# A change to a kernel

A Trainium2 kernel in Tile. Each change is traced through the code before it is run; then its result is given, and at the end why.

## The inputs

From the reference program:

~~~python
D_MODEL = 2048
BATCH = 1
SEQ = 256
DEPTH = 2
CHUNK = 64
Q_BLOCK = 128
N_MIXERS = 2
N_A = (DEPTH + 1) // 2
N_B = DEPTH // 2
SB_HEADS = 16
SB_HEAD_DIM = D_MODEL // SB_HEADS
SB_IN = 3 * SB_HEADS * SB_HEAD_DIM
DSA_HEADS = 16
DSA_KV_HEADS = 4
DSA_GROUP = DSA_HEADS // DSA_KV_HEADS
DSA_HEAD_DIM = D_MODEL // DSA_HEADS
IDX_HEADS = 16
IDX_HEAD_DIM = 64
IDX_TOPK_MAX = 256
DSA_SIZES = (DSA_HEADS * DSA_HEAD_DIM,
             DSA_KV_HEADS * DSA_HEAD_DIM,
             DSA_KV_HEADS * DSA_HEAD_DIM,
             IDX_HEADS * IDX_HEAD_DIM,
             IDX_HEAD_DIM,
             IDX_HEADS)
DSA_IN = sum(DSA_SIZES)
REL_BUCKETS = 32
REL_MAX_DIST = 128
D_FF = 4 * D_MODEL
RMS_EPS = 1e-6
kernel_name = "hybrid_stickbreak_dsa_streaming_trunk"
_drawn_inputs = setup_inputs
def setup_inputs(seed: int = 0) -> dict:
    key = jax.random.key(seed)
    ks = jax.random.split(key, 13)
    f32 = jnp.float32
    d_in = D_MODEL ** -0.5
    return {
        "x": jax.random.normal(ks[0], (BATCH, SEQ, D_MODEL), f32),
        "norm_mix": 1.0 + 0.02 * jax.random.normal(ks[1], (DEPTH, D_MODEL), f32),
        "w_in_a": jax.random.normal(ks[2], (N_A, D_MODEL, SB_IN), f32) * d_in,
        "w_out_a": jax.random.normal(ks[3], (N_A, SB_HEADS * SB_HEAD_DIM, D_MODEL), f32) * (SB_HEADS * SB_HEAD_DIM) ** -0.5,
        "w_in_b": jax.random.normal(ks[4], (N_B, D_MODEL, DSA_IN), f32) * d_in,
        "w_out_b": jax.random.normal(ks[5], (N_B, DSA_HEADS * DSA_HEAD_DIM, D_MODEL), f32) * (DSA_HEADS * DSA_HEAD_DIM) ** -0.5,
        "q_norm_b": 1.0 + 0.02 * jax.random.normal(ks[6], (N_B, DSA_HEAD_DIM), f32),
        "k_norm_b": 1.0 + 0.02 * jax.random.normal(ks[7], (N_B, DSA_HEAD_DIM), f32),
        "rel_bias": 0.5 * jax.random.normal(ks[8], (DSA_HEADS, REL_BUCKETS), f32),
        "norm_mlp": 1.0 + 0.02 * jax.random.normal(ks[9], (DEPTH, D_MODEL), f32),
        "w_up": jax.random.normal(ks[10], (DEPTH, D_MODEL, D_FF), f32) * d_in,
        "w_down": jax.random.normal(ks[11], (DEPTH, D_FF, D_MODEL), f32) * D_FF ** -0.5,
    }
def setup_inputs(seed=0):
    import zlib
    import numpy as np
    out = dict(_drawn_inputs(seed))
    spreads = {}
    factors = {'q_norm_b': 8.0, 'k_norm_b': 8.0}
    for name, (base, spread) in spreads.items():
        noise = np.random.default_rng([zlib.crc32(name.encode()), seed]).standard_normal(out[name].shape)
        drawn = base * np.exp(spread * noise) if base else spread * noise
        out[name] = __import__('jax').numpy.asarray(drawn.astype(out[name].dtype))
    for name, factor in factors.items():
        out[name] = (out[name] * factor).astype(out[name].dtype)
    return out
~~~

## The kernel

This version passes the check below. Parts that the changes do not touch are left out, as marked.

~~~python
from contextlib import ExitStack
import concourse.bass as bass
import concourse.tile as tile
from concourse import mybir
from concourse.masks import make_identity
from concourse._compat import with_exitstack
F32 = mybir.dt.float32
F32R = mybir.dt.float32r
BF16 = mybir.dt.bfloat16
AF = mybir.ActivationFunctionType
OP = mybir.AluOpType
AX = mybir.AxisListType
PSUM = bass.MemoryType.PSUM
P = 128
D = 2048
S = 256
KT = D // P
HEADS = 16
KV = 4
GRP = HEADS // KV
IDX_D = 64
FF = 4 * D
CHUNK = 64
TOPK = 64
EPS = 1e-6
SCALE = P ** -0.5
NEG = -1e38
TAKEN = -3e38
OFF = -1e30
BUCKET_FROM = list(range(8)) + [8, 12, 16, 23, 32, 46, 64, 91]
REL = 383
STEPS = ((3, 5, 9, 11), (3, 5, 9, 11))
WT = 1024
KB = WT // 512
KA = WT // 256
QB = KT // KB
QA = KT // KA
RAW = 5
LEAD = 2
PINNED = 16
HK = KT // 2
LASTF = 5
SPANS = {24: (11, 6), 32: (15, 8)}
RAWS = {"wraw": RAW, "sraw": 2}
BANK = 128
SHIFT = 8
class Raw:
    def __init__(self, src, a, b, tag="wraw"):
        self.src, self.a, self.b, self.tag, self.last, self.ap = src, a, b, tag, None, None
class Item:
    def __init__(self, raws, a, b, mm, moving=False, source=None):
        self.raws, self.a, self.b, self.mm, self.moving, self.post = raws, a, b, mm, moving, []
        self.source = source or (lambda: raws[0].ap)
def plain(src, a, b, mm, moving=False):
    return Item([Raw(src, a, b)], a, b, mm, moving)
@with_exitstack
def trunk(ctx, tc, x, norm_mix, w_in_a, w_out_a, w_in_b, w_out_b, q_norm_b, k_norm_b, rel_bias,
          norm_mlp, w_up, w_down, out):
    nc = tc.nc
    x, out = x[0], out[0]
    w_in_a, w_out_a, w_in_b, w_out_b = w_in_a[0], w_out_a[0], w_in_b[0], w_out_b[0]
    consts = ctx.enter_context(tc.tile_pool(name="consts", bufs=1))
    wpool = ctx.enter_context(tc.tile_pool(name="wpool", bufs=3))
    tmp = ctx.enter_context(tc.tile_pool(name="tmp", bufs=2))
    accp = ctx.enter_context(tc.tile_pool(name="accp", bufs=3, space=PSUM))
    auxp = ctx.enter_context(tc.tile_pool(name="auxp", bufs=2, space=PSUM))
    drp = ctx.enter_context(tc.tile_pool(name="drp", bufs=1, space=bass.MemoryType.DRAM))
    opening = tc.tile_pool(name="opening", bufs=1, reuse_waits="tile")
    early = opening.__enter__()
    act, dve, pool, pe = nc.scalar, nc.vector, nc.gpsimd, nc.tensor
    pinned = [True]
    def pin(ins):
        if pinned[0]:
            tc.keep_in_program_order(ins)
    def copy(o, i, scale=1.0):
        pin(act.activation(o, i, AF.Copy, scale=scale))
    consts.tile([P, 96], F32, name="pad")
    tmp.tile([P, 24], F32, name="pad", bufs=1)
    graw = early.tile([98, P], F32, name="graw")
    nc.scalar.dma_start(graw[0:32, :], norm_mix.rearrange("l (k p) -> (l k) p", p=P))
    act.preload_act_table_set("natural_log_exp_and_others")
    ident = consts.tile([P, P], F32, name="ident")
    make_identity(nc, ident)
    onesf = early.tile([P, P], F32, name="onesf")
    pool.memset(onesf, 1.0)
    tri = early.tile([P, P], F32R, name="tri")
    trif = early.tile([P, P], F32, name="trif")
    pool.affine_select(out=trif, in_=onesf, pattern=[[-1, P]], compare_op=OP.is_ge, fill=0.0,
                       base=0, channel_multiplier=1)
    dve.tensor_copy(tri, trif)
    ones = early.tile([P, P], F32R, name="ones")
    dve.tensor_copy(ones, onesf)
    xs = consts.tile([P, 2, D], F32, name="xs")
    xT = consts.tile([P, KT, 2, S], F32R, name="xT")
    ss = consts.tile([P, 2, 4], F32, name="ss")
    rs = consts.tile([P, 2], F32, name="rs")
    gains = consts.tile([P, 98], F32, name="gains")
    wide = {}
    def load_x(lo, hi):
        pin(nc.sync.dma_start(xs[:, :, lo:hi], x[:, lo:hi].rearrange("(t p) d -> p t d", p=P)))
    def turn_gains(lo, hi):
        ps = auxp.tile([P, 512], F32, name="aux")
        pin(pe.transpose(ps[:, lo:hi], graw[lo:hi, :], ident[lo:hi, lo:hi]))
        pin(dve.tensor_copy(gains[:, lo:hi], ps[:, lo:hi]))
    def more_gains():
        pin(nc.sync.dma_start(graw[64:96, :], norm_mlp.rearrange("l (k p) -> (l k) p", p=P)))
        pin(nc.sync.dma_start(graw[96:97, :], q_norm_b))
        pin(nc.sync.dma_start(graw[97:98, :], k_norm_b))
    def prep(c, col, squares=True, halves=(0, 1)):
        block = [xs[:, t, c * 512:(c + 1) * 512] for t in range(2)]
        if col >= 64:
            for t in range(2):
                even = tmp.tile([P, 2, S], F32, name="jc").rearrange("p a b -> p (a b)")
                copy(even, block[t], scale=rs[:, t:t + 1])
                block[t] = even
        for h in halves:
            ps = auxp.tile([P, 2, S], F32, name="aux")
            for j in range(2):
                kt = 4 * c + 2 * h + j
                ks = slice((2 * h + j) * P, (2 * h + j + 1) * P)
                for t in range(2):
                    pin(pe.transpose(ps[:, j, t * P:(t + 1) * P], block[t][:, ks], ident))
            for j in range(2):
                kt = 4 * c + 2 * h + j
                g = gains[:, col + kt:col + kt + 1]
                copy(xT[:, kt, 0, :], ps[:, j, :], scale=g)
                pin(dve.scalar_tensor_tensor(xT[:, kt, 1, :], ps[:, j, :], g,
                                             xT[:, kt, 0, :].bitcast(F32), op0=OP.mult,
                                             op1=OP.subtract))
        if squares:
            for t in range(2):
                square(c, t)
    def square(c, t):
        junk = tmp.tile([P, 512], BF16, name="junk", bufs=1)
        pin(act.activation(junk, xs[:, t, c * 512:(c + 1) * 512], AF.Square,
                           accum_out=ss[:, t, c:c + 1]))
    def rsqrt(o, m, n):
        y = tmp.tile([P, 8], F32, name="rs_y")
        z = tmp.tile([P, 8], F32, name="rs_z")
        act.activation(y[:, :n], m, AF.Ln)
        act.activation(y[:, :n], y[:, :n], AF.Exp, scale=-0.5)
        dve.tensor_mul(z[:, :n], y[:, :n], y[:, :n])
        dve.tensor_mul(z[:, :n], z[:, :n], m)
        dve.tensor_scalar(z[:, :n], z[:, :n], -0.5, 1.5, op0=OP.mult, op1=OP.add)
        dve.tensor_mul(o, y[:, :n], z[:, :n])
    def row_scale():
        m = tmp.tile([P, 2], F32, name="rs_m")
        dve.tensor_reduce(m, ss, axis=AX.X, op=OP.add)
        dve.tensor_scalar(m, m, 1.0 / D, EPS, op0=OP.mult, op1=OP.add)
        rsqrt(rs, m, 2)
    def row_scale_wide():
        ps = auxp.tile([P, 512], F32, name="aux")
        for t in range(2):
            pe.transpose(ps[:, t * P:(t + 1) * P], rs[:, t:t + 1].to_broadcast([P, P]), ident)
        dve.tensor_copy(wide["RS"], ps[:, :S])
    accs = {}
    def rows(w, r0, nr, c0, ncol):
        return w[r0:r0 + nr, c0:c0 + ncol].rearrange("(a p) c -> p a c", p=P)
    def tokens_out(items, key, w, r0, c0, lhs, q, done, n=KT, apart=False):
        def mm(wh, wl):
            if q == 0 and apart:
                accs[key] = [auxp.tile([P, 512], F32, name="aux") for _ in range(2)]
            elif q == 0:
                acc = accp.tile([P, 2, 512], F32, name="acc")
                accs[key] = [acc[:, t, :] for t in range(2)]
            acc = accs[key]
            for t in range(2):
                for j in range(KB):
                    k = KB * q + j
                    ts = slice(t * P, (t + 1) * P)
                    pin(pe.matmul(acc[t], lhs(k, 0, ts), wh[:, j, :], start=(k == 0), stop=False))
                    pin(pe.matmul(acc[t], lhs(k, 0, ts), wl[:, j, :], start=False, stop=False))
                    pin(pe.matmul(acc[t], lhs(k, 1, ts), wh[:, j, :], start=False,
                                  stop=(k == n - 1)))
        it = plain(rows(w, r0 + KB * P * q, KB * P, c0, 512), KB, 512, mm, True)
        if q == n // KB - 1:
            it.post.append(lambda: done(accs.pop(key)))
        items.append(it)
    def of(x):
        return lambda k, part, ts: x()[:, k, part, ts]
    def feats_out(items, key, w, c0, q, done):
        def mm(wh, wl):
            if q == 0:
                accs[key] = accp.tile([P, 2, 512], F32, name="acc")
            acc = accs[key]
            for j in range(KA):
                k = KA * q + j
                for m in range(2):
                    ms = slice(m * P, (m + 1) * P)
                    pe.matmul(acc[:, m, :], wh[:, j, ms], xT[:, k, :, :], start=(k == 0), stop=False)
                    pe.matmul(acc[:, m, 0:S], wl[:, j, ms], xT[:, k, 0, :], start=False,
                              stop=(k == KT - 1))
        it = plain(rows(w, KA * P * q, KA * P, c0, 256), KA, 256, mm)
        if q == QA - 1:
            it.post.append(lambda: done(accs.pop(key)))
        items.append(it)
    def joined(acc):
        c = tmp.tile([P, 2, S], F32, name="jc")
        u = tmp.tile([P, 2, S], F32, name="ju")
        copy(c, acc[:, :, S:])
        dve.tensor_add(u, acc[:, :, :S], c)
        return u
    def add_residual(c, next_col, acc, scale=None):
        for t in range(2):
            xc = xs[:, t, c * 512:(c + 1) * 512]
            if scale is None:
                dve.tensor_add(xc, acc[t], xc)
            else:
                dve.scalar_tensor_tensor(xc, acc[t], scale[:, t:t + 1], xc,
                                         op0=OP.mult, op1=OP.add)
        if next_col is not None:
            prep(c, next_col)
    def side_by_side(n, parts, m=2, late=0):
        return ([(g, q) for q in range(parts - late) for g in range(m)]
                + [(g, q) for g in range(m) for q in range(parts - late, parts)]
                + [(g, q) for g in range(m, n) for q in range(parts)])
    def out_proj(items, w, L, next_col, m):
        for g, q in side_by_side(4, QB, m, 2):
            tokens_out(items, ("wo", g), w, 0, 512 * g, of(L), q,
                       lambda acc, g=g: add_residual(g, next_col, acc))
    def mlp(l, next_col):
        sec = {}
        def begin(pl):
            sec["pool"] = pl
            sec["xS"] = pl.tile([P, 4, HK, 2, P], F32R, name="xS", bufs=1)
        def stats():
            back = tmp.tile([P, 2], F32, name="back")
            dve.reciprocal(back, rs)
            row_scale()
            sec["rs2"] = tmp.tile([P, 2], F32, name="rs2")
            dve.tensor_mul(sec["rs2"], rs, back)
            dve.tensor_mul(sec["rs2"], sec["rs2"], sec["rs2"])
        def temp(name="t2", bufs=4):
            return sec["pool"].tile([P, WT], F32, name=name, bufs=bufs)
        def whole(b, half):
            t = sec["a", half] = temp().rearrange("p (k t) -> p k t", k=4)
            ks = slice(HK * half + 4 * b, HK * half + 4 * b + 4)
            dve.tensor_add(t, xT[:, ks, 0, :].bitcast(F32), xT[:, ks, 1, :].bitcast(F32))
        def mixed(b, n):
            a11, a21 = sec["a", 0][:, :, :P], sec["a", 0][:, :, P:]
            a12, a22 = sec["a", 1][:, :, :P], sec["a", 1][:, :, P:]
            if n % 2 == 0:
                sec["d", n // 2] = temp().rearrange("p (n k t) -> p n k t", n=2, k=4)
            d = lambda m: sec["d", m // 2][:, m % 2]
            if n == 0:
                dve.tensor_sub(d(0), a21, a22)
            elif n == 1:
                dve.tensor_sub(d(1), d(0), a11)
            elif n == 2:
                dve.tensor_sub(d(2), a11, a21)
            else:
                dve.tensor_add(d(3), a12, d(1))
        def parted(b, m):
            d, x = sec["d", m], sec["xS"][:, 2 * m:2 * m + 2, 4 * b:4 * b + 4]
            for n in range(2):
                copy(x[:, n, :, 0, :], d[:, n])
            for n in range(2):
                dve.tensor_sub(x[:, n, :, 1, :], d[:, n], x[:, n, :, 0, :].bitcast(F32))
        def forms():
            out = []
            for b in range(2):
                out += [lambda b=b: whole(b, 0), lambda b=b: whole(b, 1)]
                out += [lambda b=b, n=n: mixed(b, n) for n in range(4)]
                out += [lambda b=b: parted(b, 0), lambda b=b: parted(b, 1)]
            return out
        def up_done(h, s, acc):
            u = joined(acc)
            dve.scalar_tensor_tensor(u, u, 0.0, u, op0=OP.max, op1=OP.mult)
            hi = h()[:, 2 * s:2 * s + 2, 0, :]
            copy(hi, u)
            dve.tensor_sub(h()[:, 2 * s:2 * s + 2, 1, :], u, hi.bitcast(F32))
        def h_tile(f, kind):
            if (f, kind) not in sec:
                n = {"hS": HK, "hR": 4}[kind]
                sec[f, kind] = sec["pool"].tile([P, n, 2, S], F32R, name=kind, bufs=2 if kind == "hS" else 1)
            return sec[f, kind]
        def up(f, kind, c0, n, m=0):
            its = []
            for s, q in side_by_side(n, QA, m) if m else [(s, q) for s in range(n) for q in range(QA)]:
                feats_out(its, ("up", f, s), w_up[l], c0 + 256 * s, q,
                          lambda acc, s=s: up_done(lambda: h_tile(f, kind), s, acc))
            return its
        def seven(f, c0):
            g, w = {}, w_up[l]
            quarter = lambda k, t: lambda kt, part: xT[:, HK * k + kt, part, t * P:(t + 1) * P]
            summed = lambda n: lambda kt, part: sec["xS"][:, n, kt, part, :]
            def block(k, n, s, tag):
                return Raw(rows(w, 1024 * k + 256 * s, 256, c0 + 512 * n, 512), KB, 512, tag)
            def item(raws, bank, x, s, source, opens=True):
                def mm(wh, wl):
                    acc = bank()
                    on = dict(skip_group_check=not opens)
                    for j in range(KB):
                        k = KB * s + j
                        pe.matmul(acc, x(k, 0), wh[:, j, :], start=opens and k == 0, stop=False, **on)
                        pe.matmul(acc, x(k, 0), wl[:, j, :], start=False, stop=False, **on)
                        pe.matmul(acc, x(k, 1), wh[:, j, :], start=False, stop=k == HK - 1, **on)
                return Item(raws, KB, 512, mm, True, source)
            def pair(n):
                def bank():
                    if "pair" not in g:
                        g["pair"] = accp.tile([P, 2, 512], F32, name="acc")
                    return g["pair"][:, n, :]
                return bank
            def single(name):
                def bank():
                    if name not in g:
                        g[name] = auxp.tile([P, 512], F32, name="aux")
                    return g[name]
                return bank
            first, second = [], []
            for s in range(HK // KB):
                b11, b12 = block(0, 0, s, "wraw"), block(0, 1, s, "sraw")
                b21, b22 = block(1, 0, s, "sraw"), block(1, 1, s, "sraw")
                def sums(s=s, b11=b11, b12=b12, b22=b22):
                    t = g["t", s] = temp().rearrange("p (a b) -> p a b", a=KB)
                    dve.tensor_add(b11.ap, b11.ap, b12.ap)
                    dve.tensor_add(b12.ap, b12.ap, b22.ap)
                    dve.tensor_add(t, b11.ap, b22.ap)
                    return b12.ap
                def last_sum(s=s, b21=b21):
                    dve.tensor_add(b21.ap, g["t", s], b21.ap)
                    return b21.ap
                first += [item([b11], pair(0), quarter(0, 0), s, lambda b=b11: b.ap),
                          item([b22, b12], single("v"), summed(3), s, lambda b=b22: b.ap),
                          item([], pair(1), summed(2), s, sums),
                          item([], single("z"), summed(0), s, lambda b=b11: b.ap)]
                first[-2].uses = [b11, b12, b22]
                first[-1].uses = [b11]
                second += [item([b21], single("y"), quarter(1, 0), s, lambda b=b21: b.ap),
                           item([], pair(0), summed(1), s, lambda s=s: g["t", s], False),
                           item([], pair(1), quarter(1, 1), s, last_sum, False)]
                second[-1].uses = [b21]
            def se(n):
                if "se" not in g:
                    g["se"] = sec["pool"].tile([P, 3, 512], F32, name="se", bufs=1)
                return g["se"][:, n, :]
            def flat(name):
                return tmp.tile([P, 2, S], F32, name=name).rearrange("p a b -> p (a b)")
            def between():
                copy(se(0), pair(0)())
                g["s5"] = flat("jc")
                copy(g["s5"], g["z"])
            def between2():
                dve.tensor_sub(se(1), g["s5"], pair(1)())
                dve.tensor_add(se(2), g["s5"], g["v"])
            def after():
                g["s2"] = flat("jc")
                copy(g["s2"], pair(0)())
                dve.tensor_sub(se(2), se(2), pair(0)())
                dve.tensor_sub(se(1), se(1), pair(0)())
            def after2():
                dve.tensor_add(g["s2"], pair(1)(), g["s2"])
                dve.tensor_add(se(0), g["y"], se(0))
            def square_up(c):
                dve.scalar_tensor_tensor(c, c, 0.0, c, op0=OP.max, op1=OP.mult)
            def turn(c0, c1, kt):
                h = h_tile(f, "hS")
                ps = auxp.tile([P, 2, S], F32, name="aux")
                for j in range(2):
                    for t, c in enumerate((c0, c1)):
                        cs = slice((kt + j) % 4 * P, ((kt + j) % 4 + 1) * P)
                        pe.transpose(ps[:, j, t * P:(t + 1) * P], c[:, cs], ident)
                hi = h[:, kt:kt + 2, 0, :]
                copy(hi, ps)
                dve.tensor_sub(h[:, kt:kt + 2, 1, :], ps, hi.bitcast(F32))
            ends = [after,
                    lambda: (square_up(se(2)), square_up(se(1))),
                    after2,
                    lambda: turn(se(2), se(1), 4),
                    lambda: (square_up(g["s2"]), square_up(se(0))),
                    lambda: turn(se(2), se(1), 6),
                    lambda: turn(se(0), g["s2"], 0),
                    lambda: turn(se(0), g["s2"], 2)]
            return first, second, [between, between2], ends
        def down(f, r0, kinds):
            its, parts = [], [(k, i) for k in kinds for i in range({"hS": HK, "hR": 4}[k])]
            n = len(parts)
            for g in range(4):
                for q in range(n // KB):
                    tokens_out(its, ("dn", g), w_down[l], r0, 512 * g,
                               lambda k, part, ts: sec[f, parts[k][0]][:, parts[k][1], part, ts], q,
                               lambda acc, g=g: down_done(f, g, acc), n,
                               apart=next_col is None and (f, g) == (LASTF, 3))
            return its
        def down_done(f, g, acc):
            if f < LASTF or next_col is not None:
                add_residual(g, next_col if f == LASTF else None, acc, sec["rs2"])
                return
            for t in range(2):
                for i in range(2):
                    half = slice(256 * i, 256 * i + 256)
                    cs = slice(512 * g + 256 * i, 512 * g + 256 * i + 256)
                    dve.scalar_tensor_tensor(xs[:, t, cs], acc[t][:, half], sec["rs2"][:, t:t + 1],
                                             xs[:, t, cs], op0=OP.mult, op1=OP.add)
                    (nc.sync, nc.scalar)[i].dma_start(out[t * P:(t + 1) * P, cs], xs[:, t, cs])
        def spread(many, few):
            out, n = [], 0
            for i, it in enumerate(many):
                out.append(it)
                while n < len(few) and (n + 1) * len(many) <= (i + 1) * len(few):
                    out.append(few[n])
                    n += 1
            return out + few[n:]
        def put(items, at, fs, step=1):
            for n, f in enumerate(fs):
                items[at + n * step].post.append(f)
        base = [0] + [1024 + 1536 * n for n in range(LASTF)]
        items = up(0, "hS", 0, 4, 2)
        items[2 * QA + 1].post.append(stats)
        todo = forms()
        put(items, 5, [lambda n=n: (todo[2 * n](), todo[2 * n + 1]()) for n in range(8)])
        for f in range(LASTF):
            ds = down(f, base[f], ("hS",) if f == 0 else ("hS", "hR"))
            if f + 1 < LASTF:
                ds += up(f + 1, "hR", base[f + 1] + 1024, 2)
            first, second, mid, ends = seven(f + 1, base[f + 1])
            n1, n2 = SPANS[len(ds)]
            items += spread(first, ds[:n1])
            at = len(items) - 1
            items += ds[n1:n1 + 2] + spread(second, ds[n1 + 2:n1 + 2 + n2])
            put(items, at, mid)
            at = len(items) - 1
            items += ds[n1 + 2 + n2:]
            assert len(items) - at >= 5, len(items) - at
            for n, which in enumerate(((0, 1), (2,), (3, 4), (5,), (6, 7))):
                items[at + n].post += [ends[e] for e in which]
        items += down(LASTF, base[LASTF], ("hS",))
        return items, begin
    def mixer_a():
        items = []
        st = {}
        def begin(pl):
            st["pool"] = pl
            st["vs"] = pl.tile([P, 2, D], F32, name="vs", bufs=1)
            st["oT"] = pl.tile([P, HEADS, 2, S], F32R, name="oT", bufs=1)
            st["RSq"] = pl.tile([P, S], F32, name="RSq", bufs=1)
            wide["RS"] = pl.tile([P, S], F32, name="RS", bufs=1)
        def mk(shape, name, dt=F32, bufs=2):
            return st["pool"].tile(shape, dt, name=name, bufs=bufs)
        def v_done(g, acc):
            for t in range(2):
                copy(st["vs"][:, t, g * 512:(g + 1) * 512], acc[t], scale=rs[:, t:t + 1])
        def qk_done(which, hp, acc):
            u = joined(acc)
            r = mk([P, 2, S], which + "T")
            by = st["RSq"] if which == "q" else wide["RS"]
            dve.tensor_mul(r, u, by.unsqueeze(1).to_broadcast([P, 2, S]))
            st[which, hp] = r
        def z_step(hp):
            q, k = st.pop(("q", hp)), st.pop(("k", hp))
            acc = accp.tile([P, 2, 512], F32, name="acc")
# ... lines 453 to 456 left out
            copy(z, acc.rearrange("p a b -> p (a b)")[:, :768])
            e = mk([P, 768], "e", bufs=1)
            dve.scalar_tensor_tensor(e, z, -1.0, z, op0=OP.mult, op1=OP.min)
            act.activation(e, e, AF.Exp)
            act.activation(e, e, AF.Ln, bias=1.0)
            dve.scalar_tensor_tensor(e, z, 0.0, e, op0=OP.max, op1=OP.add)
            causal(e)
            sph = mk([P, 768], "sph", F32R)
# ... lines 465 to 468 left out
        def causal(e):
            for v in (e[:, 0:512].rearrange("p (h t) -> p h t", h=2)[:, :, 0:P],
                      e[:, 512:768].rearrange("p (h t) -> p h t", h=2)):
                pool.affine_select(out=v, in_=v, pattern=[[0, 2], [1, P]], compare_op=OP.is_gt,
                                   fill=0.0, base=0, channel_multiplier=-1)
        def tail_step(hp):
            z, sph, spl = st.pop(("sp", hp))
            acc = accp.tile([P, 2, 512], F32, name="acc")
            late = acc[:, 0, :].rearrange("p (h t) -> p h t", h=2)[:, :, P:S]
            pe.matmul(acc[:, 0, :], tri, sph[:, 0:512], start=True, stop=False)
            for sp in (sph, spl):
                pe.matmul(late, ones, sp[:, 512:768].rearrange("p (h t) -> p h t", h=2),
                          start=False, stop=False)
            pe.matmul(acc[:, 0, :], tri, spl[:, 0:512], start=False, stop=True)
# ... lines 483 to 485 left out
            dve.tensor_sub(a, z, acc.rearrange("p a b -> p (a b)")[:, :768])
            act.activation(a, a, AF.Exp)
            causal(a)
            st["a", hp] = a
        def o_step(hp):
            a, vs, oT = st.pop(("a", hp)), st["vs"], st["oT"]
            ps = auxp.tile([P, 2, S], F32, name="aux")
            for h in range(2):
                hs = slice((2 * hp + h) * P, (2 * hp + h + 1) * P)
                pe.matmul(ps[:, h, :], vs[:, 0, hs], a[:, h * S:(h + 1) * S], start=True, stop=False)
                pe.matmul(ps[:, h, P:S], vs[:, 1, hs], a[:, 512 + h * P:512 + (h + 1) * P],
                          start=False, stop=True)
            oh = oT[:, 2 * hp:2 * hp + 2, 0, :]
            copy(oh, ps)
            dve.tensor_sub(oT[:, 2 * hp:2 * hp + 2, 1, :], ps, oh.bitcast(F32))
        def stats():
            row_scale()
            row_scale_wide()
            dve.tensor_scalar_mul(st["RSq"], wide["RS"], SCALE)
        for g, q in side_by_side(4, QB):
            tokens_out(items, ("v", g), w_in_a, 0, 2 * D + 512 * g, of(lambda: xT), q,
                       lambda acc, g=g: v_done(g, acc))
        for c in range(1, 4):
            items[8 // KB * c - 3].post.append(lambda c=c: prep(c, 0, False))
        for c in range(2, 4):
            items[8 // KB * c - 7].post.append(lambda c=c: load_x(512 * c, 512 * c + 512))
        for n, at in enumerate((3, 4, 6, 7, 8, 10, 11, 12)):
            items[at].post.append(lambda n=n: square(n // 2, n % 2))
        items[2 * QB - 2].post.insert(0, stats)
        b = len(items)
        for hp in range(8):
            for which, c0 in (("q", 0), ("k", D)):
                for q in range(QA):
                    feats_out(items, (which, hp), w_in_a, c0 + 256 * hp, q,
                              lambda acc, which=which, hp=hp: qk_done(which, hp, acc))
        out_proj(items, w_out_a, lambda: st["oT"], 64, 2)
        for hp in range(8):
            n = b + 2 * QA * (hp + 1)
            for d, f in ((0, z_step), (4, tail_step), (7, o_step)):
                items[n + d].post.append(lambda f=f, hp=hp: f(hp))
        return items, begin
    bv_d = drp.tile([HEADS, P, REL], F32, name="bv_d")
    bias = {}
    def bias_rows(pl):
        rb = tmp.tile([P, 32], F32, name="rb", bufs=1)
        tc.keep_in_program_order(nc.scalar.dma_start(
            rb, rel_bias.unsqueeze(1).to_broadcast([HEADS, P // HEADS, 32])))
        bv = pl.tile([P, REL + 1], F32, name="bv", bufs=1)[:, :REL]
        for k, (lo, hi) in enumerate(zip(BUCKET_FROM, BUCKET_FROM[1:] + [256])):
            pool.tensor_copy(bv[:, 256 - hi:256 - lo], rb[:, k:k + 1].to_broadcast([P, hi - lo]))
            lo, hi = max(lo, 1), min(hi, 128)
            if lo < hi:
                pool.tensor_copy(bv[:, 255 + lo:255 + hi],
                                 rb[:, 16 + k:17 + k].to_broadcast([P, hi - lo]))
        bias["rows"] = bv
    def bias_spread(n):
        to = bv_d.rearrange("h (r q) d -> (h r) q d", r=P // HEADS)[:, 4 * n:4 * n + 4, :]
        tc.keep_in_program_order(
            nc.scalar.dma_start(to, bias["rows"].unsqueeze(1).to_broadcast([P, 4, REL])))
    def mixer_b():
        items = []
        st = {}
        def mk(shape, name, dt=F32, bufs=1):
            return st["pool"].tile(shape, dt, name=name, bufs=bufs)
        def begin(pl):
            st["pool"] = pl
            st["oT"] = mk([P, HEADS, 2, S], "oT", F32R)
            st["qiT"] = mk([P, 8, S], "w8")
            st["kiT"] = mk([P, S], "kiT")
            wide["RS"] = mk([P, S], "RS")
            st["wi"] = tmp.tile([P, 2, HEADS], F32, name="wi", bufs=1)
            st["sc"] = mk([P, 384], "sc")
            st["mask"] = mk([P, 384], "mask")
            st["kT"] = mk([P, KV, S], "kT")
            st["vh"] = mk([P, 2, 512], "vh", F32R)
            st["vl"] = mk([P, 2, 512], "vl", F32R)
        TOKS = (slice(0, P), slice(P, 384))
        def stats():
            row_scale()
            row_scale_wide()
        def qi_done(m, acc):
            c = tmp.tile([P, 2, S], F32, name="jc")
            copy(c, acc[:, :, S:])
            dve.tensor_add(st["qiT"][:, 2 * m:2 * m + 2, :], acc[:, :, :S], c)
        def ki_part(q):
            def mm(wh, wl):
                if q == 0:
                    accs["ki"] = accp.tile([P, 2, 512], F32, name="acc")
                acc = accs["ki"]
                for j in range(8):
                    k = 8 * q + j
                    pe.matmul(acc[:80, 0, :], wh[:, j, :], xT[:, k, :, :], start=(k == 0), stop=False)
                    pe.matmul(acc[:80, 0, 0:S], wl[:, j, :], xT[:, k, 0, :], start=False,
                              stop=(k == KT - 1))
            return plain(rows(w_in_b, 8 * P * q, 8 * P, 4096, 80), 8, 80, mm)
        def ki_done():
            acc = accs.pop("ki")
            c = tmp.tile([P, 2, S], F32, name="jc")[:, 0, :]
            u = tmp.tile([P, 2, S], F32, name="ju")[:, 0, :]
            copy(c[:80, :], acc[:80, 0, S:])
            dve.tensor_add(u[:80, :], acc[:80, 0, :S], c[:80, :])
            kiT = st["kiT"]
            dve.tensor_mul(kiT[0:64, :], u[0:64, :], wide["RS"][0:64, :])
            nc.scalar.dma_start(kiT[64:128, :], kiT[0:64, :])
            st["u"] = u
        def wi_step():
            u = st.pop("u")
            ps = auxp.tile([P, 512], F32, name="aux")
            for t in range(2):
                pe.transpose(ps[:, t * P:t * P + 80], u[:80, t * P:(t + 1) * P], ident[:80, :80])
            r32 = tmp.tile([P, 2], F32, name="r32")
            dve.tensor_scalar_mul(r32, rs, HEADS ** -0.5 * IDX_D ** -0.5)
            for t in range(2):
                dve.tensor_scalar(st["wi"][:, t, :], ps[:, t * P + 64:t * P + 80], rs[:, t:t + 1],
                                  r32[:, t:t + 1], op0=OP.mult, op1=OP.mult)
        def score_step(m):
            kiT, sc = st["kiT"], st["sc"]
            halves = [slice(0, 64), slice(64, P)]
            ps = accp.tile([P, 2, 512], F32, name="acc")
            for ts, cs, w in ((slice(0, P), TOKS[0], P), (slice(P, S), TOKS[1], S)):
# ... lines 606 to 620 left out
        def admit():
            dve.memset(st["sc"][0:64, 64:P], NEG)
            dve.memset(st["sc"][0:64, P + 192:384], NEG)
        def top_step():
            for cs in TOKS:
                m8 = tmp.tile([P, 8], F32, name="m8")
                s = st["sc"][:, cs]
                dve.max(out=m8, in_=s)
                dve.match_replace(out=s, in_to_replace=m8, in_values=s, imm_value=TAKEN)
        def mask_step():
            dve.tensor_scalar(st["mask"], st["sc"], -2e38, OFF, op0=OP.is_gt, op1=OP.mult)
        def bias_load(n):
            b = st["bias", n] = mk([P, GRP, 384], "bias", bufs=2)
            for cs, w, base in ((TOKS[0], P, 255), (TOKS[1], S, 127)):
                src = bass.AP(tensor=bv_d.tensor, offset=bv_d.offset + GRP * n * P * REL + base,
                              ap=[[REL - 1, P], [P * REL, GRP], [1, w]])
                nc.scalar.dma_start(b[:, :, cs], src)
        def bias_mask(n, h):
            b = st["bias", n][:, h:h + 2]
            tc.keep_in_program_order(
                dve.tensor_tensor(b, b, st["mask"].unsqueeze(1).to_broadcast([P, 2, 384]), op=OP.add))
        def normed(acc, key):
# ... lines 643 to 646 left out
            sq = tmp.tile([P, 8], F32, name="nsq")
            for t in range(2):
                for h in range(GRP):
                    junk = tmp.tile([P, 512], BF16, name="junk", bufs=1)
# ... lines 651 to 653 left out
            y = tmp.tile([P, 8], F32, name="nry")
# ... lines 655 to 658 left out
        def turned(key, dst, gain):
            r = st.pop(key)
            for t in range(2):
                ps = auxp.tile([P, GRP, P], F32, name="aux")
                for h in range(GRP):
                    pe.transpose(ps[:, h, :], r[:, t, h, :], ident)
                copy(dst[:, :, t * P:(t + 1) * P], ps, scale=gain)
        def v_done(acc):
            for t in range(2):
                copy(st["vh"][:, t, :], acc[t], scale=rs[:, t:t + 1])
                dve.scalar_tensor_tensor(st["vl"][:, t, :], acc[t], rs[:, t:t + 1],
                                         st["vh"][:, t, :].bitcast(F32), op0=OP.mult, op1=OP.subtract)
        def q_turn(n):
            st["qT"] = mk([P, GRP, S], "qTb")
            turned(("qn", n), st["qT"], gains[:, 96:97])
        def logits_step(n):
            qT, kT, b = st.pop("qT"), st["kT"], st.pop(("bias", n))
            l = st["p", n] = mk([P, GRP, 384], "w8")
            mx = tmp.tile([P, 2, GRP], F32, name="mx")
            sm = tmp.tile([P, 2, GRP], F32, name="sm")
            for t, lo, hi in ((0, 0, GRP), (1, 0, GRP // 2), (1, GRP // 2, GRP)):
                cs, w, hs = TOKS[t], P * (t + 1), slice(lo, hi)
                ps = auxp.tile([P, hi - lo, w], F32, name="aux")
# ... lines 682 to 692 left out
        def turn_step(n):
            l = st.pop(("p", n))
            ph, pl = st["pT", n] = mk([P, 3, 512], "ph", F32R), mk([P, 3, 512], "pl", F32R)
            for c in range(3):
                ps = auxp.tile([P, GRP, P], F32, name="aux")
                for h in range(GRP):
                    pe.transpose(ps[:, h, :], l[:, h, c * P:(c + 1) * P], ident)
                ps = ps.rearrange("p h t -> p (h t)")
                copy(ph[:, c, :], ps)
                dve.tensor_sub(pl[:, c, :], ps, ph[:, c, :].bitcast(F32))
        def o_step(n):
# ... lines 704 to 706 left out
            for t, parts in ((0, ((0, 0),)), (1, ((0, 1), (1, 2)))):
                ps = auxp.tile([P, GRP, P], F32, name="aux")
# ... lines 709 to 732 left out
        out_proj(items, w_out_b, lambda: st["oT"], 80, 3)
        def at(i, f, *a):
            items[i].post.append(lambda: f(*a))
        at(k0 + 1, wi_step)
# ... lines 737 to 752 left out
    items = [it for sec in sections for it in sec[0]]
    first = {}
    n = 0
    for its, begin in sections:
        first[n] = begin
        n += len(its)
    parts = {}
# ... lines 760 to 767 left out
    def load(raw):
        home = wpool if raw.tag == "wraw" else now[0]
        raw.ap = home.tile([P, WT], F32, name=raw.tag, bufs=RAWS[raw.tag])[:, :raw.a * raw.b].rearrange(
            "p (a b) -> p a b", a=raw.a)
        pin(nc.sync.dma_start(raw.ap, raw.src))
    def loads(done, most=None):
        n, full = 0, set()
        for raw in list(queue):
# ... lines 776 to 785 left out
    def split(i):
        if i < len(items):
            it = items[i]
            pair = wpool.tile([P, 2 * WT + BANK], F32R, name="w")
            at = SHIFT if it.moving else 0
            wh, wl = (pair[:, at + h * WT:at + h * WT + it.a * it.b].rearrange(
                "p (a b) -> p a b", a=it.a) for h in range(2))
            raw = it.source()
            copy(wh, raw)
            pin(dve.tensor_sub(wl, raw, wh.bitcast(F32)))
            parts[i] = wh, wl
# ... lines 797 to 814 left out
    for i, it in enumerate(items):
        if i in first:
# ... lines 817 to 821 left out
            section = tc.tile_pool(name=f"section{i}", bufs=1, reuse_waits="tile")
# ... lines 823 to 831 left out
_INS = ["x", "norm_mix", "w_in_a", "w_out_a", "w_in_b", "w_out_b", "q_norm_b", "k_norm_b", "rel_bias",
        "norm_mlp", "w_up", "w_down"]
_OUTS = [((1, 256, 2048), "float32")]
def kernel(**inputs):
# ... lines 836 to 840 left out
    for name in _INS:
        a = np.ascontiguousarray(inputs[name])
        arrays[f"in_{name}_dram"] = a
        args.append(nc.dram_tensor(f"in_{name}_dram", a.shape, mybir.dt.from_np(a.dtype),
                                   kind="ExternalInput").ap())
    for i, (shape, dtype) in enumerate(_OUTS):
        args.append(nc.dram_tensor(f"out_{i}_dram", shape, mybir.dt.from_np(np.dtype(dtype)),
# ... lines 848 to 853 left out
~~~

## The check

Each version is built for the chip and then run in the instruction-level simulator with its race detector on. The run must end, and the outputs must be finite and agree with the reference within bounds. A version can fail by a data race, a semaphore race, a deadlock, NaN or inf, wrong values, a read of memory that it has not written, or a refusal by the build. The simulator fills memory that was never written with NaN and refuses most reads of bytes that still belong to an earlier tile. Tile gives a tile its slot at its first write; tiles of one tag take their slots in the order in which the code first writes them, while other ready work may be reordered; a deadlock over slots is found when the kernel is built.

## Change 1, to the kernel above

~~~diff
--- before.py
+++ after.py
@@ -39,9 +39,10 @@
 LEAD = 2
 PINNED = 16
 HK = KT // 2
-LASTF = 5
-SPANS = {24: (11, 6), 32: (15, 8)}
-RAWS = {"wraw": RAW, "sraw": 2}
+LASTF = 7
+SPAN = (9, 2, 5)
+EARLY = 5
+RAWS = {"wraw": RAW, "sraw": 4}
 BANK = 128
 SHIFT = 8
 class Raw:
@@ -263,22 +264,24 @@
                 out += [lambda b=b, n=n: mixed(b, n) for n in range(4)]
                 out += [lambda b=b: parted(b, 0), lambda b=b: parted(b, 1)]
             return out
+        def square_up(c):
+            act.activation(c, c, AF.Relu)
+            act.activation(c, c, AF.Square)
         def up_done(h, s, acc):
             u = joined(acc)
-            dve.scalar_tensor_tensor(u, u, 0.0, u, op0=OP.max, op1=OP.mult)
+            square_up(u)
             hi = h()[:, 2 * s:2 * s + 2, 0, :]
             copy(hi, u)
             dve.tensor_sub(h()[:, 2 * s:2 * s + 2, 1, :], u, hi.bitcast(F32))
-        def h_tile(f, kind):
-            if (f, kind) not in sec:
-                n = {"hS": HK, "hR": 4}[kind]
-                sec[f, kind] = sec["pool"].tile([P, n, 2, S], F32R, name=kind, bufs=2 if kind == "hS" else 1)
-            return sec[f, kind]
-        def up(f, kind, c0, n, m=0):
+        def h_tile(f):
+            if f not in sec:
+                sec[f] = sec["pool"].tile([P, HK, 2, S], F32R, name="hS", bufs=2)
+            return sec[f]
+        def up():
             its = []
-            for s, q in side_by_side(n, QA, m) if m else [(s, q) for s in range(n) for q in range(QA)]:
-                feats_out(its, ("up", f, s), w_up[l], c0 + 256 * s, q,
-                          lambda acc, s=s: up_done(lambda: h_tile(f, kind), s, acc))
+            for s, q in side_by_side(4, QA):
+                feats_out(its, ("up", s), w_up[l], 256 * s, q,
+                          lambda acc, s=s: up_done(lambda: h_tile(0), s, acc))
             return its
         def seven(f, c0):
             g, w = {}, w_up[l]
@@ -315,18 +318,18 @@
                 def sums(s=s, b11=b11, b12=b12, b22=b22):
                     t = g["t", s] = temp().rearrange("p (a b) -> p a b", a=KB)
                     dve.tensor_add(b11.ap, b11.ap, b12.ap)
-                    dve.tensor_add(b12.ap, b12.ap, b22.ap)
+                    pool.dma_start(b12.ap, b22.src, accum_op=OP.add)
                     dve.tensor_add(t, b11.ap, b22.ap)
-                    return b12.ap
+                    return b22.ap
                 def last_sum(s=s, b21=b21):
                     dve.tensor_add(b21.ap, g["t", s], b21.ap)
                     return b21.ap
                 first += [item([b11], pair(0), quarter(0, 0), s, lambda b=b11: b.ap),
-                          item([b22, b12], single("v"), summed(3), s, lambda b=b22: b.ap),
-                          item([], pair(1), summed(2), s, sums),
-                          item([], single("z"), summed(0), s, lambda b=b11: b.ap)]
-                first[-2].uses = [b11, b12, b22]
-                first[-1].uses = [b11]
+                          item([b12, b22], single("v"), summed(3), s, sums),
+                          item([], single("z"), summed(0), s, lambda b=b11: b.ap),
+                          item([], pair(1), summed(2), s, lambda b=b12: b.ap)]
+                first[-2].uses = [b11]
+                first[-1].uses = [b12]
                 second += [item([b21], single("y"), quarter(1, 0), s, lambda b=b21: b.ap),
                            item([], pair(0), summed(1), s, lambda s=s: g["t", s], False),
                            item([], pair(1), quarter(1, 1), s, last_sum, False)]
@@ -347,40 +350,33 @@
             def after():
                 g["s2"] = flat("jc")
                 copy(g["s2"], pair(0)())
+                dve.tensor_add(se(0), g["y"], se(0))
                 dve.tensor_sub(se(2), se(2), pair(0)())
+            def after2():
                 dve.tensor_sub(se(1), se(1), pair(0)())
-            def after2():
                 dve.tensor_add(g["s2"], pair(1)(), g["s2"])
-                dve.tensor_add(se(0), g["y"], se(0))
-            def square_up(c):
-                dve.scalar_tensor_tensor(c, c, 0.0, c, op0=OP.max, op1=OP.mult)
-            def turn(c0, c1, kt):
-                h = h_tile(f, "hS")
-                ps = auxp.tile([P, 2, S], F32, name="aux")
-                for j in range(2):
+            def turn(n, c0, c1):
+                h, kts = h_tile(f), slice(4 * n, 4 * n + 4)
+                acc = accp.tile([P, 2, 512], F32, name="acc")
+                ps = acc.rearrange("p a (k t) -> p (a k) t", k=2)
+                for k in range(4):
                     for t, c in enumerate((c0, c1)):
-                        cs = slice((kt + j) % 4 * P, ((kt + j) % 4 + 1) * P)
-                        pe.transpose(ps[:, j, t * P:(t + 1) * P], c[:, cs], ident)
-                hi = h[:, kt:kt + 2, 0, :]
+                        pe.transpose(ps[:, k, t * P:(t + 1) * P], c[:, k * P:(k + 1) * P], ident)
+                hi = h[:, kts, 0, :]
                 copy(hi, ps)
-                dve.tensor_sub(h[:, kt:kt + 2, 1, :], ps, hi.bitcast(F32))
-            ends = [after,
+                dve.tensor_sub(h[:, kts, 1, :], ps, hi.bitcast(F32))
+            ends = [after, after2,
                     lambda: (square_up(se(2)), square_up(se(1))),
-                    after2,
-                    lambda: turn(se(2), se(1), 4),
-                    lambda: (square_up(g["s2"]), square_up(se(0))),
-                    lambda: turn(se(2), se(1), 6),
-                    lambda: turn(se(0), g["s2"], 0),
-                    lambda: turn(se(0), g["s2"], 2)]
+                    lambda: (square_up(se(0)), square_up(g["s2"])),
+                    None, lambda: turn(1, se(2), se(1)), None, lambda: turn(0, se(0), g["s2"])]
             return first, second, [between, between2], ends
-        def down(f, r0, kinds):
-            its, parts = [], [(k, i) for k in kinds for i in range({"hS": HK, "hR": 4}[k])]
-            n = len(parts)
+        def down(f):
+            its = []
             for g in range(4):
-                for q in range(n // KB):
-                    tokens_out(its, ("dn", g), w_down[l], r0, 512 * g,
-                               lambda k, part, ts: sec[f, parts[k][0]][:, parts[k][1], part, ts], q,
-                               lambda acc, g=g: down_done(f, g, acc), n,
+                for q in range(HK // KB):
+                    tokens_out(its, ("dn", g), w_down[l], 1024 * f, 512 * g,
+                               lambda k, part, ts: sec[f][:, k, part, ts], q,
+                               lambda acc, g=g: down_done(f, g, acc), HK,
                                apart=next_col is None and (f, g) == (LASTF, 3))
             return its
         def down_done(f, g, acc):
@@ -405,27 +401,29 @@
         def put(items, at, fs, step=1):
             for n, f in enumerate(fs):
                 items[at + n * step].post.append(f)
-        base = [0] + [1024 + 1536 * n for n in range(LASTF)]
-        items = up(0, "hS", 0, 4, 2)
-        items[2 * QA + 1].post.append(stats)
+        ds = up()
+        ds[2 * QA + 1].post.append(stats)
         todo = forms()
-        put(items, 5, [lambda n=n: (todo[2 * n](), todo[2 * n + 1]()) for n in range(8)])
-        for f in range(LASTF):
-            ds = down(f, base[f], ("hS",) if f == 0 else ("hS", "hR"))
-            if f + 1 < LASTF:
-                ds += up(f + 1, "hR", base[f + 1] + 1024, 2)
-            first, second, mid, ends = seven(f + 1, base[f + 1])
-            n1, n2 = SPANS[len(ds)]
+        put(ds, 5, [lambda n=n: (todo[2 * n](), todo[2 * n + 1]()) for n in range(8)])
+        for f in range(LASTF + 1):
+            ds += down(f)
+        items, late = ds[:16 - EARLY], []
+        ds = ds[16 - EARLY:]
+        n1, n2, n3 = SPAN
+        for f in range(1, LASTF + 1):
+            first, second, mid, ends = seven(f, 1024 * f)
             items += spread(first, ds[:n1])
+            for n, e in late:
+                items[n].post.append(e)
             at = len(items) - 1
-            items += ds[n1:n1 + 2] + spread(second, ds[n1 + 2:n1 + 2 + n2])
+            items += ds[n1:n1 + n2] + spread(second, ds[n1 + n2:n1 + n2 + n3])
             put(items, at, mid)
             at = len(items) - 1
-            items += ds[n1 + 2 + n2:]
-            assert len(items) - at >= 5, len(items) - at
-            for n, which in enumerate(((0, 1), (2,), (3, 4), (5,), (6, 7))):
-                items[at + n].post += [ends[e] for e in which]
-        items += down(LASTF, base[LASTF], ("hS",))
+            late = [(at + n, e) for n, e in enumerate(ends) if e]
+            ds = ds[n1 + n2 + n3:]
+        items += ds
+        for n, e in late:
+            items[n].post.append(e)
         return items, begin
     def mixer_a():
         items = []
~~~

### Trace

1. Hunks in order.
   - Constants: LASTF becomes 7, SPANS becomes SPAN (9, 2, 5), EARLY is 5, and tag "sraw" grows from 2 to 4 slots.
   - `square_up` moves to ScalarE (Relu, then Square, in place).
   - `h_tile` drops kind "hR". `up()` covers 4 groups only.
   - `sums`: b12 += b22 becomes an accumulating DMA from `b22.src` on the gpsimd queue. The function now returns `b22.ap` and becomes the source of the "v" item; z and pair(1) swap places, and `uses` moves.
   - `after`/`after2` are regrouped. `turn` takes an accp tile (2 banks) for eight transposes.
   - `down(f)` has 16 items, with rows 1024*f.
   - Assembly: one `ds` list, cut 5 items before the end of `up`. Ends are hung on items of the next block through `late`.

2. Space. The removed "hR" was 4*2*256*4 = 8192 bytes in one slot. Two more "sraw" slots of 1024*4 bytes add 8192. The net in the section pool is zero. PSUM stays at 3*2 + 2 = 8 banks.

3. Does the algebra of `sums` survive? b11 becomes b11+b12 and t becomes b11+b12+b22 with the original b22. b12 becomes b12+b22 through DRAM, which still holds the original b22. The "v" item takes b22, z takes b11+b12 and pair(1) takes b12+b22, against summed(3), summed(0) and summed(2) as before. The values agree.

4. Is the accumulating DMA legal and ordered? The Trainium skill's DMA page gives accumulation to the GpSimd queue only, and that is where it is issued. It also warns about another access to the same bytes in flight. Tile tracks b12: the sync load and the `tensor_add` reading it come earlier in the code, the split of pair(1) later, and Tile emits a wait for each pair. F32 goes to F32 and both shapes are [128, 2, 512]. No fault here.

5. ScalarE squaring. `joined` yields SBUF F32 and Relu followed by Square gives max(u,0)^2, as before. `se` and "jc" are F32 tiles in SBUF, also legal.

6. List lengths. QA = 4, so `up()` gives 16 items; each `down` gives 4*4 = 16; `ds` has 16 + 8*16 = 144. `items` takes ds[0..10]. Seven blocks take 16 each, 112 in all, leaving 21: five of down(6) and sixteen of down(7). Row offsets 1024*f reach 8192. The counts close.

7. Is h written before its first read? In `spread(first, 9)` the few-items land at positions 2, 5, 8, 11, 13, 16, 19, 22, 24. For f=2, down(1) starts at position 16. The ends of f=1 sit at at+5 and at+7, positions 4 and 6, so both turns are traced first. hS has two slots: h(2) takes h(0)'s slot in f=3, while down(0)'s last read was at position 13 of f=2. This holds for a middle f too.

8. The forms now overlap the first block. `put(ds, 5, ...)` hangs pair n on ds[5+n]. Within b=1: whole(1,0) and whole(1,1) on ds[9]; mixed 0 and 1 on ds[10]; mixed 2 and 3 on ds[11]; parted 0 and 1 on ds[12]. `spread` puts first[0] at item 11, first[1] at item 12, ds[11] at item 13 and ds[12] at item 16.
   Is xS ready for its readers? s=0 and s=1 read kt 0..3, written by b=0 on ds[8]. s=2 reads kt 4, 5 from position 14 on, after ds[12]. In trace order it is ready.

9. Do four "t2" slots hold what is now alive together? `temp(name="t2", bufs=4)` is unchanged and serves both the forms and `g["t", s]`. first[1] at item 12 has source `sums`, called by `split(12)`. The main loop is left out, but the split must precede item 12's matmuls, since they take wh and wl, hence it precedes item 13's post. First writes of the tag therefore run:
   - b=0: whole 0, whole 1, d01, d23, all finished by parted on ds[8];
   - b=1: W0 and W1 on ds[9], D01 on ds[10], and T0 from `sums` of s=0 (just before or after D01);
   - then D23, first written by mixed 2 on ds[11], item 13.

   With b=0's four released, W0, W1, D01 and T0 fill the four slots. D23 is the fifth.

10. Can one of the four be freed before D23's first write?
   - W0: `dve.tensor_sub(d(2), a11, a21)` reads it, and that is the instruction writing D23.
   - W1: `dve.tensor_add(d(3), a12, d(1))` reads it, writing into D23.
   - D01: the same instruction reads d(1).
   - T0: read by the split of the second-phase item `lambda s=s: g["t", s]` and by `last_sum`, both in `second`, after all 16 items of `first`.

   So only T0 could be freed without D23.

11. Could reordering run T0's readers early? `split` writes a "w" tile, three slots, first written in code order. The second-phase split lies more than 25 items after item 12, behind the splits of first's s=2 and s=3 items, so with three slots all but at most two of the w tiles written before it must have been released by then. Four of those s=2 and s=3 items have matmuls that read `summed(3)` or `summed(2)` at kt 4 to 7, that is xS for b=1, n=3 or n=2, which parted(1, 1) writes from sec["d", 1], the tile D23. Hence T0 waits on the matmuls of at least two of these four, they wait on D23, and D23 waits on a slot held by W0, W1, D01 or T0. The cycle is closed on every order, whichever side of D01 the write of T0 falls.

12. Did the earlier layout avoid this? There the first block began at item 16, its sums item at 17, and the last form stood at item 12. Tile T0 came after D23, whose predecessors W0 and W1 could then be released by mixed 3, so four slots were enough. Pulling five items of `up` into the block is what puts T0 ahead of D23.

13. Remaining places. `turn` on accp: `pair` is last read in `after2` (at+1), the turns come at at+5 and at+7, and one down accumulator plus the next pair leave a third slot. In `after`, "y" is read at at+0, before the next "v" writes aux. Nothing there comes earlier than the t2 cycle.

14. Weighing. The slot cycle on tag "t2" in the first mlp section is forced by printed lines and independent of schedule, and Tile finds it at build time, before any value is computed. The accumulating DMA, the space and the hS reuse all closed. The forecast is a deadlock over slots.

Verdict before the run: it deadlocks (chance of passing: 4 in 100).

### Result

The version deadlocked.

~~~text
DeadlockException: Deadlock detected!
Tile t2_3607 (needed by I-3608, InstTensorTensor from kernel.py::251) is waiting for a slot of tag 't2' (without tag= or offset=, a tile's tag is its name) of pool 'section128' (bufs=4); all of that tag's slots are held by t2_3526, t2_3528, t2_3531, t2_3553.
Tile wraw_3796 (needed by I-3797, InstDMACopy from kernel.py::770) is waiting for a slot of tag 'wraw' (without tag= or offset=, a tile's tag is its name) of pool 'wpool' (bufs=5); all of that tag's slots are held by wraw_3428, wraw_3581, wraw_3690, wraw_3711, wraw_3767.
Tile sraw_3834 (needed by I-3835, InstDMACopy from kernel.py::770) is waiting for a slot of tag 'sraw' (without tag= or offset=, a tile's tag is its name) of pool 'section128' (bufs=4); all of that tag's slots are held by sraw_3462, sraw_3627, sraw_3722, sraw_3724.
Tile w_3831 (needed by I-3832, InstActivation from kernel.py::77) is waiting for a slot of tag 'w' (without tag= or offset=, a tile's tag is its name) of pool 'wpool' (bufs=3); all of that tag's slots are held by w_3751, w_3804, w_3815.
If the tiles on a line above must be live at the same time, raise bufs= for their tag or give some of them another tag.
  line 847, in kernel: with tile.TileContext(nc, schedule_with_timeline_sim=True) as tc:
~~~

## Trying a fix

Steps 9 to 11 found this: `t2_3607`, wanted by I-3608, is the tile of `mixed` 2 and 3, shut out by `t2_3526`, `t2_3528`, `t2_3531` and `t2_3553`. The forms must write all their "t2" tiles before the first `sums` does.

~~~diff
--- before.py
+++ after.py
@@ -405,5 +405,5 @@
         ds[2 * QA + 1].post.append(stats)
         todo = forms()
-        put(ds, 5, [lambda n=n: (todo[2 * n](), todo[2 * n + 1]()) for n in range(8)])
+        put(ds, 2, [lambda n=n: (todo[2 * n](), todo[2 * n + 1]()) for n in range(8)])
         for f in range(LASTF + 1):
             ds += down(f)
~~~

The eight pairs now hang on `ds[2]` to `ds[9]`. With `LEAD = 2`, the split of item 12 likely comes at item 10, so all eight form tiles precede T0, and `mixed` and `parted` free them for the four T tiles. xT is complete before item 0, as `up` needs all of it. Space stays unchanged. The risk is a second fault hidden behind this one, in the "sraw" slots or the late turns, which no run has yet reached. Chance of passing: 72 in 100.

The patched version read memory that it had not written, or went out of bounds.

~~~text
RuntimeError: Attempt to read data for sbuf tensor hS_8103 (id: 1045) accessed memory that's potentially conflicting with
  - hS_6817 (line 278, id: 880)
~~~

### A second try, on top of the first

The slot deadlock is gone and a fault that it hid now shows. A read of `hS_8103` met bytes still owned by `hS_6817`, an earlier "hS" tile. After block 7, `ds` holds 21 items: five of `down(6)` at `at + 1` to `at + 5`, then `down(7)` from `at + 6`. Its first item reads kt 0 and 1, which `turn(0, ...)` writes, yet `late` hangs that turn on `at + 7`. Step 7 looked only at blocks followed by another `spread(first, ...)`, where the next `down` begins at position 16. The last block has no such items in between. The final loop must therefore hang every end no later than item `len(items) - 17`, the last one before `down(LASTF)`; the loop inside the blocks is sound and stays.

~~~diff
--- before.py
+++ after.py
@@ -424,5 +424,5 @@
         items += ds
         for n, e in late:
-            items[n].post.append(e)
+            items[min(n, len(items) - 17)].post.append(e)
         return items, begin
     def mixer_a():
~~~

`len(items) - 17` is `at + 5`, so both turns follow each other there, after both squarings and before the first matmul of `down(7)`. Both layers use the same loop. On "acc", the accumulator of `down(6)` and the pair have no later readers, so three slots hold the two turns and the next accumulator in turn. The "hS" slot is free once `down(5)` has ended. The remaining risk is a late fault in values or in the accumulating DMA. Chance of passing: 85 in 100.

The patched version passed the check.

The run confirms both mended orders, the forms before `sums` and `turn(0)` before `down(7)`; the patched version was not run on a chip. The patch cures, giving up only the two-item gap between the last turns. That the final loop "must" hang them there is too strong: `down(LASTF)` could read kt 4 to 7 first. Nor "must" the forms come before `sums`: a fifth "t2" slot, where the space allows it, would let `t2_3607` be written as well. Try 1 guessed at the left-out splits; its "as `up` needs all of it" is no reason, since item 0 reads only kt 0 to 3.

## Why change 1 failed

The rule for the deadlock is Tile's slot allocation: tiles of one tag share `bufs` slots, and a held slot must become free without the waiting tile. In the passing kernel the seven products began after all of `up(0, ...)` and the forms, so `g["t", s]` came after the last form tile. The waits on "wraw", "sraw" and "w" are likely the queue behind "t2".

The rule for the second fault is that a read is tied to the writes traced before it. A read traced ahead of the write that it needs does not wait for it; here it found bytes still with the earlier tile. Before the change the ends sat on `at` to `at + 4`, and five items of the preceding `down` filled `at + 1` to `at + 5`, so `down(LASTF)` began after every turn. Stretching the ends to `at + 7` lost that.

On a chip. The build stops while the instructions are being ordered, so no program exists and nothing reaches a chip.

The trace in hindsight. Steps 9 to 11 decided the first fault.

Step 12 is false in one number: in the earlier layout `sums` was the source of `first[2]`, which `spread(first, ds[:11])` puts at item 19, not 17; T0 still came after D23.

Step 7 says that it holds "for a middle f too" and leaves out the last one, so step 14 is wrong to close the hS reuse. The second item of `down(7)`, at `at + 7`, is affected as well: it reads kt 2 and 3, and its matmuls are traced before the `turn(0, ...)` hung on that same item.

Steps 9 and 11 inferred the left-out main loop's order of splits; the outcome fits it. The patched version keeps the accumulating DMA and the ScalarE squaring, and it passed with them, though no run tested either alone.

To carry over. When a block is moved earlier so that two users of one tag overlap, list that tag's first writes in the new code order and check that each waiting tile's slot can be freed without the tile itself. When work is hung on items of the next block, check the last block apart, where no next block follows.
